# A change to a kernel

A Trainium2 kernel in Tile. Each change is traced through the code before it is run; then its result is given, and at the end why.

## The inputs

From the reference program:

~~~python
D_MODEL = 1024
BATCH = 1
SEQ = 512
DEPTH = 1
GLA_HEADS = 4
GLA_DK = 128
GLA_DV = 256
GLA_KEY = GLA_HEADS * GLA_DK
GLA_VAL = GLA_HEADS * GLA_DV
GLA_GATE_RANK = 16
GLA_GATE_NORM = 16.0
GLA_CHUNK = 64
SSM_INNER = 2 * D_MODEL
SSM_HEADDIM = 64
SSM_HEADS = SSM_INNER // SSM_HEADDIM
SSM_GROUPS = 4
SSM_HPG = SSM_HEADS // SSM_GROUPS
SSM_STATE = 128
SSM_CONV = 4
SSM_CHUNK = 128
SSM_BC = SSM_GROUPS * SSM_STATE
SSM_XBC = SSM_INNER + 2 * SSM_BC
FFN_HIDDEN = 2816
FFN_CONV = 3
PLE_DIM = 256
EPS = 1e-6
IN_SPLITS = (GLA_KEY, GLA_KEY, GLA_VAL, GLA_VAL, GLA_GATE_RANK,
             SSM_INNER, SSM_XBC, SSM_HEADS, D_MODEL, D_MODEL)
IN_WIDTH = sum(IN_SPLITS)
kernel_name = "hybrid_gla_ssd_gated_merge_block"
_first_inputs = setup_inputs
_narrow_inputs = setup_inputs
~~~

The reference program's inputs, by name, type and shape:

~~~text
x: float32 [1, 512, 1024]
p: float32 [1, 1, 512, 256]
mixer_norm: float32 [1, 1024]
w_in: float32 [1, 1024, 10288]
w_gla_gate: float32 [1, 16, 512]
b_gla_gate: float32 [1, 512]
gla_norm: float32 [1, 256]
w_ssm_conv: float32 [1, 4, 3072]
b_ssm_conv: float32 [1, 3072]
dt_bias: float32 [1, 32]
a_log: float32 [1, 32]
d_skip: float32 [1, 32]
ssm_norm: float32 [1, 2048]
w_branch_a: float32 [1, 1024, 1024]
w_branch_b: float32 [1, 2048, 1024]
w_out: float32 [1, 1024, 1024]
ffn_norm: float32 [1, 1024]
w_ffn_up: float32 [1, 1024, 5632]
w_ffn_conv: float32 [1, 3, 2816]
b_ffn_conv: float32 [1, 2816]
w_ffn_down: float32 [1, 2816, 1024]
ple_norm: float32 [1, 1024]
w_ple_gate: float32 [1, 1024, 1024]
w_ple_proj: float32 [1, 256, 1024]
final_norm: float32 [1024]
~~~

## The kernel

This version passes the check below. Parts that the changes do not touch are left out, as marked.

~~~python
from contextlib import ExitStack
import concourse.bass as bass
import concourse.tile as tile
from concourse import mybir
from concourse.masks import make_identity
from concourse._compat import with_exitstack
F32 = mybir.dt.float32
R = mybir.dt.float32r
AF = mybir.ActivationFunctionType
ALU = mybir.AluOpType
PSUM = bass.MemoryType.PSUM
P = 128
T = 512
NT = 4
D = 1024
KD = 8
EPS = 1e-6
GH = 4
GDV = 256
SG = 4
HPG = 8
FH = 2816
KF = FH // P
OFF_Q, OFF_K, OFF_V, OFF_G, OFF_ALR = 0, 512, 1024, 2048, 3072
OFF_Z = 3088
OFF_X = OFF_Z + 2048
OFF_DT = OFF_X + 3072
OFF_GA = OFF_DT + 32
OFF_GB = OFF_GA + 1024
TCARGS = dict(schedule_with_timeline_sim=True)
def f32(ap):
    return ap.bitcast(F32)
@with_exitstack
def tile_hybrid_block(
    ctx: ExitStack,
    tc: tile.TileContext,
    x,
    p,
    mixer_norm,
    w_in,
    w_gla_gate,
    d_skip,
    params,
    w_branch_a,
    w_branch_b,
    w_out,
    ffn_norm,
    w_ffn_up,
    w_ffn_down,
    ple_norm,
    w_ple_gate,
    w_ple_proj,
    final_norm,
    out,
):
    nc = tc.nc
    V, S, G, TE = nc.vector, nc.scalar, nc.gpsimd, nc.tensor
    cp = ctx.enter_context(tc.tile_pool(name="cp", bufs=1))
    wp = ctx.enter_context(tc.tile_pool(name="wp", bufs=1))
    hp = ctx.enter_context(tc.tile_pool(name="hp", bufs=1))
    rx = ctx.enter_context(ExitStack())
    rp = [rx.enter_context(tc.tile_pool(name="rp", bufs=1)), 2]
    pmm = ctx.enter_context(tc.tile_pool(name="pmm", bufs=1, space=PSUM))
    psm = ctx.enter_context(tc.tile_pool(name="psm", bufs=1, space=PSUM))
    def mm_ps(name):
        return pmm.tile([P, T], F32, tag="mm", name=name, bufs=4)
    def sm_ps(name):
        return psm.tile([P, T], F32, tag="sm", name=name, bufs=4)
    ident = cp.tile([P, P], F32, name="ident")
    make_identity(nc, ident)
    neghalf = cp.tile([P, 4], F32, name="neghalf")
    G.memset(neghalf, -0.5)
    cmask = cp.tile([P, P], F32, name="cmask")
    G.memset(cmask, 1.0)
    G.affine_select(
        out=cmask, in_=cmask, pattern=[[1, P]], compare_op=ALU.is_ge, fill=0.0,
        base=0, channel_multiplier=-1,
    )
    gmask = cp.tile([P, P], F32, name="gmask")
    G.memset(gmask, 1.0)
    G.affine_select(
        out=gmask, in_=gmask, pattern=[[1, P]], compare_op=ALU.is_ge, fill=0.0,
        base=0, channel_multiplier=-1,
    )
    G.memset(gmask[:64, 64:], 0.0)
    sel64 = cp.tile([64, 32], R, name="sel64")
    V.tensor_copy(sel64[0:32, :], ident[0:32, 0:32])
    V.tensor_copy(sel64[32:64, :], ident[32:64, 32:64])
    prm = cp.tile([P, 232], F32, name="prm")
    dsk = cp.tile([P, 32], F32, name="dsk")
    def load_params():
        nc.sync.dma_start(prm, params)
        nc.sync.dma_start(dsk, d_skip.to_broadcast([P, 32]))
    cw = prm[:, 0:96].rearrange("p (n k) -> p n k", k=4)
    cb = prm[:, 96:120]
    ssn = prm[:, 120:136]
    bga = prm[:, 136:140]
    gln = prm[:, 140:142]
    fw = prm[:, 142:208].rearrange("p (n k) -> p n k", k=3)
    fb = prm[:, 208:230]
    dtb = prm[:32, 230:231]
    alog = prm[:32, 231:232]
    def gain_bc(pool, name, src):
        t = pool.tile([P, D], F32, tag="gain", name=name, bufs=1)
        nc.sync.dma_start(t, src.to_broadcast([P, D]))
        return t
    nuid = [0]
    def uid():
        nuid[0] += 1
        return nuid[0]
    class ahead:
        def __init__(self, by=100000):
            self.by = by
        def __enter__(self):
            self.p = tc.cur_priority
            tc.cur_priority = self.p - self.by
        def __exit__(self, *a):
            tc.cur_priority = self.p
    def wload(parts, kt, ncols):
        raw = rp[0].tile([P, kt, ncols], F32, tag="raw", name=f"raw{uid()}", bufs=rp[1])
        c = 0
        for src in parts:
            n = src.shape[1]
            nc.sync.dma_start(
                raw[:, :, c : c + n], src.rearrange("(k p) n -> p k n", p=P)
            )
            c += n
        return raw
    def wsplit(raw, a, b, bufs=4, eng=V):
        u = uid()
        hi = wp.tile([P, a, b], R, tag="whi", name=f"whi{u}", bufs=bufs)
        lo = wp.tile([P, a, b], R, tag="wlo", name=f"wlo{u}", bufs=bufs)
        S.copy(hi, raw)
        eng.tensor_tensor(lo, raw, f32(hi), op=ALU.subtract)
        return hi, lo
    def mm3(ps, lh, ll, rh, rl, first, last):
        TE.matmul(ps, lhsT=lh, rhs=rh, start=first, stop=False)
        TE.matmul(ps, lhsT=lh, rhs=rl, start=False, stop=False)
        TE.matmul(ps, lhsT=ll, rhs=rh, start=False, stop=last)
    def proj_a(srcs, act, nk, emit, halves=False, raws=None):
        ah, al = act
        i = 0
# ... lines 143 to 163 left out
        while i < len(srcs):
# ... lines 165 to 185 left out
            i += n
    def proj_b(src, act, nk, emit, tail=False, split_last=False):
        pss = [mm_ps(f"pb{uid()}") for _ in range(NT)]
        ws = []
        for k0 in range(0, nk, 4):
            n = min(4, nk - k0)
            with ahead():
                raw = wload([src[k0 * P : (k0 + n) * P, :]], n, 512)
                for k1 in range(0, n, 2):
                    ws.append(wsplit(raw[:, k1 : k1 + 2, :], 2, 512))
# ... lines 196 to 214 left out
        if split_last:
# ... lines 216 to 218 left out
            for q in range(2):
                ps = pss[t][:, :256] if q == 0 else mm_ps(f"pb{uid()}")[:, :256]
                c = slice(256 * q, 256 * q + 256)
                for k in range(nk):
# ... lines 223 to 229 left out
    STEPS = (
# ... lines 231 to 238 left out
    def combine(pool, g2, ch, cl, j):
        t = pool.tile([P, 4, 256], F32, tag="cmb", name=f"cmb{uid()}", bufs=1)
        a1, a21, a22 = g2[:, :, :256], g2[:, 0, 256:], g2[:, 1, 256:]
        V.tensor_tensor(t[:, 0, :], a22, a21, op=ALU.subtract)
        V.tensor_tensor(t[:, 3, :], t[:, 0, :], a1[:, 0, :], op=ALU.add)
        V.tensor_tensor(t[:, 1, :], a1[:, 0, :], a21, op=ALU.subtract)
        V.tensor_tensor(t[:, 2, :], t[:, 3, :], a1[:, 1, :], op=ALU.subtract)
        for c, src in ((slice(0, 2), a1), (2, a22), (3, t[:, 0, :]), (slice(5, 7), t[:, 1:3, :])):
            S.copy(ch[:, c, j, :], src)
            V.tensor_tensor(cl[:, c, j, :], src, f32(ch[:, c, j, :]), op=ALU.subtract)
        S.activation(ch[:, 4, j, :], t[:, 3, :], AF.Copy, scale=-1.0)
        V.scalar_tensor_tensor(
            out=cl[:, 4, j, :], in0=t[:, 3, :], scalar=-1.0, in1=f32(ch[:, 4, j, :]),
            op0=ALU.mult, op1=ALU.subtract,
        )
    def weights(r, v, parts, kh):
        n = len(parts)
        if n < 3:
            raw = r[parts] = rp[0].tile([P, kh, 512], F32, tag="raw", name=f"raw{uid()}", bufs=rp[1])
            for i, q in enumerate(parts):
                blk = v[int(q[0]) - 1][:, :, 512 * int(q[1]) - 512 : 512 * int(q[1])]
                if i == 0:
                    nc.sync.dma_start(raw, blk)
                else:
                    nc.gpsimd.dma_start(raw, blk, accum_op=ALU.add)
# ... lines 264 to 270 left out
        return raw
    def strassen(src, ch, cl, kh, add):
        v = src.rearrange("(k two p) n -> two p k n", two=2, p=P)
        banks, r = {}, {}
        for n, (c, parts, b, th, h, sign) in enumerate(STEPS):
# ... lines 276 to 279 left out
            if new:
                banks[b] = [sm_ps(f"s{b}{uid()}") for _ in range(2)]
            for t in range(2):
                ps = banks[b][t]
                tok = slice(t * P, (t + 1) * P)
                for k in range(kh):
                    hi, lo = ws[k // 2]
                    a_h, a_l = ch[:, c, k, tok], cl[:, c, k, tok]
                    TE.matmul(ps, lhsT=a_h, rhs=hi[:, k % 2, :], start=new and k == 0, stop=False, skip_group_check=True)
                    TE.matmul(ps, lhsT=a_h, rhs=lo[:, k % 2, :], start=False, stop=False, skip_group_check=True)
                    TE.matmul(ps, lhsT=a_l, rhs=hi[:, k % 2, :], start=False, stop=k == kh - 1, skip_group_check=True)
                with ahead(50000):
                    add(2 * th + t, h, ps, sign, n)
            yield
    def rsqrt_mean(dst, ssq, inv, n):
        G.tensor_scalar(out=dst, in0=ssq, scalar1=inv, scalar2=EPS, op0=ALU.mult, op1=ALU.add)
        G.tensor_tensor(dst, dst, neghalf[:, :n], op=ALU.pow)
    class Norm:
        def __init__(self, pool, xt, name, tag="xn", bufs=2):
            self.x = [xt[:, :512], xt[:, 512:]]
            self.name = name
            xn = pool.tile([P, 2, 512], F32, tag=tag, name=name, bufs=bufs)
            self.xn = [xn[:, h, :] for h in range(2)]
            self.ss = cp.tile([P, 4], F32, tag="ss", name=name + "s", bufs=4)
            self.rs = cp.tile([P, 1], F32, tag="rs", name=name + "r", bufs=4)
            self.n = 0
        def square(self, h, a=0, b=512, eng=None):
            if eng is V:
                V.scalar_tensor_tensor(
                    out=self.xn[h][:, a:b], in0=self.x[h][:, a:b], scalar=1.0 / D, in1=self.x[h][:, a:b],
                    op0=ALU.mult, op1=ALU.mult, accum_out=self.ss[:, self.n : self.n + 1],
                )
            else:
                S.activation(self.xn[h][:, a:b], self.x[h][:, a:b], AF.Square, scale=D**-0.5, accum_out=self.ss[:, self.n : self.n + 1])
            self.n += 1
        def gather(self):
            n = self.n - 1
            V.tensor_scalar(
                out=self.ss[:, n : n + 1], in0=self.ss[:, n : n + 1],
                scalar1=EPS if n == 0 else self.ss[:, n - 1 : n], scalar2=None, op0=ALU.add,
            )
        def rstd(self):
            self.gather()
            G.tensor_tensor(self.rs, self.ss[:, self.n - 1 : self.n], neghalf[:, :1], op=ALU.pow)
        def scaled(self, gain, h):
            V.scalar_tensor_tensor(
                out=self.xn[h], in0=self.x[h], scalar=self.rs, in1=gain[:, 512 * h : 512 * h + 512],
                op0=ALU.mult, op1=ALU.mult,
            )
            return self.xn[h]
        def gained(self, gain, h):
            G.tensor_tensor(self.xn[h], self.x[h], gain[:, 512 * h : 512 * h + 512], op=ALU.mult)
        def scaled_gained(self, h, eng):
            if eng is V:
                V.tensor_scalar(out=self.xn[h], in0=self.xn[h], scalar1=self.rs, scalar2=None, op0=ALU.mult)
            else:
                S.activation(self.xn[h], self.xn[h], AF.Copy, scale=self.rs)
            return self.xn[h]
    def transpose_split(xn, dst, t, h, name):
        dh, dl = dst
        tok = slice(t * P, (t + 1) * P)
        ps = sm_ps(f"{name}{h}")
        for k in range(4):
            TE.transpose(ps[:, k * P : (k + 1) * P], xn[:, k * P : (k + 1) * P], ident)
        pv = ps.rearrange("p (k t) -> p k t", k=4)
        S.copy(dh[:, 4 * h : 4 * h + 4, tok], pv)
        V.tensor_tensor(
            dl[:, 4 * h : 4 * h + 4, tok], pv, f32(dh[:, 4 * h : 4 * h + 4, tok]), op=ALU.subtract
        )
    def norm_T(nm, gain, dst, t):
        nm.rstd()
        for h in range(2):
            transpose_split(nm.scaled(gain, h), dst, t, h, nm.name + "T")
    def new_hT(name):
        return (
            hp.tile([P, KD, T], R, tag="hTh", name=name + "h"),
            hp.tile([P, KD, T], R, tag="hTl", name=name + "l"),
        )
    hT = new_hT("h1")
    tiles0 = [16, 20, 0, 1]
    srcs0 = [w_in[:, OFF_X + ct * P : OFF_X + (ct + 1) * P] for ct in tiles0]
    with tc.tile_pool(name="xin", bufs=1, reuse_waits="tile") as xin:
        with ahead(200000):
            xts = [xin.tile([P, D], F32, name=f"xt{t}") for t in range(NT)]
            raw0 = [rp[0].tile([P, KD, 2 * P], F32, tag="raw", name=f"raw0_{i}", bufs=rp[1]) for i in range(2)]
            def load_x(t):
                nc.sync.dma_start(xts[t], x[t * P : (t + 1) * P, :])
            def load_w(i):
                nc.sync.dma_start(
                    raw0[i // 2][:, :, i % 2 * P : (i % 2 + 1) * P], srcs0[i].rearrange("(k p) n -> p k n", p=P)
                )
            load_x(0)
            g1 = gain_bc(xin, "g1", mixer_norm)
            load_x(1)
            load_w(0)
            load_x(2)
            load_w(1)
            load_x(3)
            load_w(2)
            load_w(3)
            nms = [Norm(xin, xts[t], f"xn{t}", bufs=4) for t in range(NT)]
            def sq(t):
                nms[t].square(0)
                nms[t].gather()
                nms[t].square(1, eng=V if t < 2 else None)
            def w0(i, eng=V):
                return wsplit(raw0[i // 2][:, :, i % 2 * P : (i % 2 + 1) * P], KD, P, eng=eng)
            sq(0)
            sq(1)
            norm_T(nms[0], g1, hT, 0)
            ws0 = [w0(0, G)]
            norm_T(nms[1], g1, hT, 1)
            for t in (2, 3):
                sq(t)
                ws0.append(w0(t - 1))
                for h in range(2):
                    nms[t].gained(g1, h)
                nms[t].rstd()
                for h in range(2):
                    transpose_split(nms[t].scaled_gained(h, V), hT, t, h, nms[t].name + "T")
            ws0.append(w0(3))
    load_params()
    mx = ctx.enter_context(ExitStack())
    ap_ = mx.enter_context(tc.tile_pool(name="accp", bufs=1, reuse_waits="tile"))
    accb = ap_.tile([P, KD, T], F32, name="accb")
    dx = ExitStack()
    dts = dx.enter_context(tc.tile_pool(name="dts", bufs=1, side="right"))
    alr = dts.tile([48, T], F32, name="alr")
    wgt = dts.tile([48, 512], F32, name="wgt")
    nc.sync.dma_start(wgt[32:48, :], w_gla_gate)
    qt = dts.tile([P, NT, P], F32, name="qt")
    ncsT = dts.tile([P, T], R, name="ncsT")
    cdb = dts.tile([P, NT, 32], F32, name="cdb")
    sx = ExitStack()
    sp = sx.enter_context(tc.tile_pool(name="sp", bufs=1, reuse_waits="tile"))
    sel = sp.tile([P, 2, HPG, P], R, name="sel")
    if True:
        pick = sp.tile([P, 2, P], F32, tag="S", name="pick", bufs=2)
        G.memset(pick, 0.0)
        for v in range(2):
            G.affine_select(
                out=pick[:, v, :], in_=pick[:, v, :], pattern=[[1, P]], compare_op=ALU.not_equal, fill=1.0,
                base=64 - 64 * v, channel_multiplier=-1,
            )
        G.memset(pick[64:65, 0, :64], 0.0)
        G.memset(pick[64:65, 0, 64:], 1.0)
        G.memset(pick[64:65, 1, :], 0.0)
        G.tensor_copy(sel[64:], pick[64:].unsqueeze(2).to_broadcast([64, 2, HPG, P]))
    def heads(ap, c0, g):
        return qt[:, c0, ap + 8 * g : ap + 8 * g + 8].unsqueeze(2).to_broadcast([P, 8, 64])
    def h8(ap):
        return ap.rearrange("p (j d) -> p j d", j=8)
    st = {}
    def ssd_tiles(g):
        Xg = sp.tile([P, NT, 512], F32, tag="Xg", name=f"Xg{g}", bufs=2)
        BT = sp.tile([P, T], F32, tag="BT", name=f"BT{g}", bufs=2)
        CT = sp.tile([P, T], F32, tag="CT", name=f"CT{g}", bufs=2)
        st.setdefault(g, {}).update(X=Xg, BT=BT, CT=CT)
    def ssd_proj(g, lo, hi, halves=False, raws=None):
        Xg, BT, CT = st[g]["X"], st[g]["BT"], st[g]["CT"]
        tiles = [16 + g, 20 + g] + [4 * g + i for i in range(4)]
        def emit(i, ps):
            i += lo
            ct = tiles[i]
            acc = sp.tile([P, T], F32, tag="acc", name=f"acc{ct}", bufs=2)
            S.activation(acc, ps, AF.Identity, scale=cw[:, ct, 3:4], bias=cb[:, ct : ct + 1])
            for s in (1, 2, 3):
                V.scalar_tensor_tensor(
                    out=acc[:, s:], in0=ps[:, : T - s], scalar=cw[:, ct, 3 - s : 4 - s], in1=acc[:, s:],
                    op0=ALU.mult, op1=ALU.add,
                )
            if i == 0:
                S.activation(BT, acc, AF.Silu)
            elif i == 1:
                S.activation(CT, acc, AF.Silu)
            else:
                S.activation(acc, acc, AF.Silu)
                pt = sm_ps(f"xt_{ct}")
                for c in range(NT):
                    TE.transpose(pt[:, c * P : (c + 1) * P], acc[:, c * P : (c + 1) * P], ident)
                S.copy(Xg[:, :, (i - 2) * P : (i - 1) * P], pt.rearrange("p (c d) -> p c d", c=NT))
        proj_a(
            [w_in[:, OFF_X + ct * P : OFF_X + (ct + 1) * P] for ct in tiles[lo:hi]], hT, KD, emit, halves, raws,
        )
    def ssd_z(g):
        sz = [sp.tile([P, 512], F32, tag="sz", name=f"sz{g}_{t}", bufs=4) for t in range(NT)]
        st.setdefault(g, {})["sz"] = sz
        proj_b(
            w_in[:, OFF_Z + 512 * g : OFF_Z + 512 * (g + 1)], hT, KD,
            lambda t, ps: S.activation(sz[t], ps, AF.Silu),
        )
    def ssd_pre(g):
        Xg, BT, CT = st[g]["X"], st[g]["BT"], st[g]["CT"]
        ps = sm_ps(f"bt{g}")
        for c in range(NT):
            TE.transpose(ps[:, c * P : (c + 1) * P], BT[:, c * P : (c + 1) * P], ident)
        Bt = sp.tile([P, NT, P], F32, tag="Bt", name=f"Btok{g}", bufs=1)
        S.copy(Bt, ps.rearrange("p (c n) -> p c n", c=NT))
        ps = sm_ps(f"sc{g}")
        for c in range(NT):
            cc = slice(c * P, (c + 1) * P)
            TE.matmul(ps[:, cc], lhsT=BT[:, cc], rhs=CT[:, cc], start=True, stop=True)
        sc = sp.tile([P, NT, P], F32, tag="sc", name=f"scm{g}", bufs=1)
        V.tensor_tensor(
            sc, ps.rearrange("p (c l) -> p c l", c=NT), cmask.unsqueeze(1).to_broadcast([P, NT, P]), op=ALU.mult
        )
        G.tensor_copy(
            sel[:64], sel64[:, 8 * g : 8 * g + 8].unsqueeze(1).unsqueeze(3).to_broadcast([64, 2, HPG, P])
        )
        Ls = [sp.tile([P, HPG, P], F32, tag="L", name=f"L{g}_{c}", bufs=4) for c in range(NT)]
        for j in range(HPG):
            h = 8 * g + j
            pb = sm_ps(f"bc{h}").rearrange("p (c v l) -> p c v l", c=NT, v=2)
            nv = ncsT.rearrange("p (c v l) -> p c v l", c=NT, v=2)
            for v in range(2):
                TE.matmul(pb[:, :, v, :], lhsT=sel[:, v, j, :], rhs=nv[:, :, v, :], start=True, stop=True)
            for c in range(NT):
                S.activation(
                    Ls[c][:, j, :].rearrange("p (v l) -> p v l", v=2), pb[:, c], AF.Exp, scale=-1.0,
                    bias=qt[:, c, 32 + h : 33 + h],
                )
        st[g].update(Bt=Bt, Ls=Ls, sc=sc)
    def ssd_core(g):
        Xg, CT, Bt, Ls, sc = (st[g][k] for k in ("X", "CT", "Bt", "Ls", "sc"))
        state = None
        if True:
            for c in range(NT):
                L = Ls[c]
                cc = slice(c * P, (c + 1) * P)
                V.tensor_tensor(L, L, sc[:, c : c + 1, :].to_broadcast([P, HPG, P]), op=ALU.mult)
                xdt = sp.tile([P, 512], F32, tag="xdt", name=f"xdt{g}_{c}", bufs=2)
                V.tensor_tensor(h8(xdt), h8(Xg[:, c, :]), heads(0, c, g), op=ALU.mult)
                po = None
                if c > 0:
                    po = sm_ps(f"yo{g}_{c}")
                    TE.matmul(po, lhsT=CT[:, cc], rhs=state, start=True, stop=True)
                py = sm_ps(f"yd{g}_{c}")
                for j in range(HPG):
                    TE.matmul(
                        py[:, j * 64 : (j + 1) * 64], lhsT=L[:, j, :], rhs=xdt[:, j * 64 : (j + 1) * 64],
                        start=True, stop=True,
                    )
                if c < NT - 1:
                    xdc = sp.tile([P, 512], F32, tag="xdc", name=f"xdc{g}_{c}", bufs=2)
                    G.tensor_tensor(h8(xdc), h8(Xg[:, c, :]), heads(96, c, g), op=ALU.mult)
                    pst = sm_ps(f"st{g}_{c}")
                    TE.matmul(pst, lhsT=Bt[:, c, :], rhs=xdc, start=True, stop=True)
                    ns = sp.tile([P, 512], F32, tag="S", name=f"S{g}_{c}", bufs=2)
                    if c == 0:
                        S.copy(ns, pst)
                    else:
                        G.tensor_tensor(
                            h8(ns), h8(state),
                            cdb[:, c, 8 * g : 8 * g + 8].unsqueeze(2).to_broadcast([P, 8, 64]), op=ALU.mult,
                        )
                        V.tensor_tensor(ns, ns, pst, op=ALU.add)
                G.tensor_tensor(
                    h8(Xg[:, c, :]), h8(Xg[:, c, :]),
                    dsk[:, 8 * g : 8 * g + 8].unsqueeze(2).to_broadcast([P, 8, 64]), op=ALU.mult,
                )
                V.tensor_tensor(Xg[:, c, :], Xg[:, c, :], py, op=ALU.add)
                if c > 0:
                    yt = sp.tile([P, 512], F32, tag="yt", name=f"yt{g}_{c}", bufs=2)
                    V.tensor_tensor(h8(yt), h8(po), heads(64, c, g), op=ALU.mult)
                    V.tensor_tensor(Xg[:, c, :], Xg[:, c, :], yt, op=ALU.add)
                if c < NT - 1:
                    state = ns
    def ssd_gate(g):
        Xg, sz = st[g]["X"], st[g]["sz"]
        ss = cp.tile([P, 4], F32, tag="ss4", name=f"yss{g}", bufs=2)
        rs = cp.tile([P, 4], F32, tag="rs4", name=f"yrs{g}", bufs=2)
        for c in range(NT):
            V.tensor_tensor(Xg[:, c, :], Xg[:, c, :], sz[c], op=ALU.mult)
            S.activation(sz[c], Xg[:, c, :], AF.Square, accum_out=ss[:, c : c + 1])
        rsqrt_mean(rs, ss, 1.0 / 512, 4)
        for c in range(NT):
            V.tensor_scalar(out=Xg[:, c, :], in0=Xg[:, c, :], scalar1=rs[:, c : c + 1], scalar2=None, op0=ALU.mult)
        obh = sp.tile([P, 4, T], R, tag="obh", name=f"obh{g}", bufs=1)
        obl = sp.tile([P, 4, T], R, tag="obl", name=f"obl{g}", bufs=1)
        for k in range(4):
            ps = sm_ps(f"ot{g}_{k}")
            for c in range(NT):
                TE.transpose(ps[:, c * P : (c + 1) * P], Xg[:, c, k * P : (k + 1) * P], ident)
            gcol = ssn[:, 4 * g + k : 4 * g + k + 1]
            S.activation(obh[:, k, :], ps, AF.Copy, scale=gcol)
            V.scalar_tensor_tensor(
                out=obl[:, k, :], in0=ps, scalar=gcol, in1=f32(obh[:, k, :]), op0=ALU.mult, op1=ALU.subtract
            )
        st[g]["ob"] = (obh, obl)
    def ssd_branch(g):
        def emit(n, ps):
            if g == 0:
                S.copy(accb[:, n, :], ps)
            else:
                V.tensor_tensor(accb[:, n, :], accb[:, n, :], ps, op=ALU.add)
        proj_a(
            [w_branch_b[512 * g : 512 * (g + 1), n * P : (n + 1) * P] for n in range(KD)],
            st[g]["ob"], 4, emit,
        )
    ssd_tiles(0)
    ssd_proj(0, 0, 4, True, ws0)
    if True:
        raw = wload([w_in[:, OFF_DT : OFF_DT + 32], w_in[:, OFF_ALR : OFF_ALR + 16]], KD, 48)
        dhi, dlo = wsplit(raw, KD, 48)
        ps = mm_ps("psdt")
        for k in range(KD):
            mm3(ps[:48, :], dhi[:, k, :], dlo[:, k, :], hT[0][:, k, :], hT[1][:, k, :], k == 0, k == KD - 1)
        S.copy(alr[32:48, :], ps[32:48, :])
        go = ahead(60000)
        go.__enter__()
        def tl(tag, name, rows=32):
            return sp.tile([rows, T], F32, tag=tag, name=name, bufs=2)
        xr, ab = tl("xdt", "dt_x"), tl("xdt", "dt_ab")
        s1, s2 = tl("xdc", "dt_s1"), tl("xdc", "dt_s2")
        qq, Q = tl("yt", "dt_q"), tl("yt", "dt_Q", P)
        smask = tl("S", "smask")
        G.memset(smask, 1.0)
        G.memset(smask.rearrange("p (c l) -> p c l", c=NT)[:, :, 0:1], 0.0)
        far = sp.tile([P, 64], F32, tag="S", name="far", bufs=2)
        G.memset(far, 2.0**100)
        G.affine_select(
            out=far, in_=far, pattern=[[-1, 64]], compare_op=ALU.is_ge, fill=0.0, base=-65, channel_multiplier=1,
        )
        G.memset(far[64:65, :], 2.0**100)
        G.tensor_copy(
            ncsT[64:, :].rearrange("p (c l) -> p c l", l=64), far[64:, :].unsqueeze(1).to_broadcast([64, 8, 64])
        )
        ae = cp.tile([32, 1], F32, name="ae")
        S.activation(ae, alog, AF.Exp)
        V.tensor_scalar(out=xr, in0=ps[:32, :], scalar1=dtb, scalar2=None, op0=ALU.add)
        V.scalar_tensor_tensor(out=ab, in0=xr, scalar=-1.0, in1=xr, op0=ALU.mult, op1=ALU.max)
        S.activation(ab, ab, AF.Exp, scale=-1.0)
        V.tensor_scalar(out=s1, in0=ab, scalar1=2.0, scalar2=None, op0=ALU.add)
        V.reciprocal(s1, s1)
        V.tensor_tensor(s1, ab, s1, op=ALU.mult)
        V.tensor_tensor(s2, s1, s1, op=ALU.mult)
        V.tensor_scalar(out=qq, in0=s2, scalar1=1.0 / 15.0, scalar2=None, op0=ALU.mult)
        for k in range(6, 0, -1):
            V.scalar_tensor_tensor(
                out=qq, in0=qq, scalar=1.0 / (2 * k + 1), in1=s2, op0=ALU.add, op1=ALU.mult
            )
        V.scalar_tensor_tensor(out=qq, in0=qq, scalar=1.0, in1=s1, op0=ALU.add, op1=ALU.mult)
        V.tensor_scalar(out=xr, in0=xr, scalar1=0.0, scalar2=None, op0=ALU.max)
        V.scalar_tensor_tensor(out=xr, in0=qq, scalar=2.0, in1=xr, op0=ALU.mult, op1=ALU.add)
        S.copy(Q[0:32, :], xr)
        V.tensor_scalar(out=s1, in0=xr, scalar1=ae, scalar2=None, op0=ALU.mult)
        V.tensor_tensor_scan(out=s2, data0=smask, data1=s1, initial=0.0, op0=ALU.mult, op1=ALU.add)
        S.copy(Q[32:64, :], s2)
        S.copy(ncsT[0:32, :], s2)
        V.tensor_tensor(ab, s2, f32(ncsT[0:32, :]), op=ALU.subtract)
        S.copy(ncsT[32:64, :], ab)
        S.activation(Q[64:96, :], s2, AF.Exp, scale=-1.0)
        s2v = s2.rearrange("p (c l) -> p c l", c=NT)
        V.tensor_tensor(
            s1.rearrange("p (c l) -> p c l", c=NT), s2v, s2v[:, :, P - 1 : P].to_broadcast([32, NT, P]),
            op=ALU.subtract,
        )
        S.activation(s1, s1, AF.Exp)
        V.tensor_tensor(qq, s1, xr, op=ALU.mult)
        S.copy(Q[96:128, :], qq)
        ps = sm_ps("psq")
        for c in range(NT):
            TE.transpose(ps[:, c * P : (c + 1) * P], Q[:, c * P : (c + 1) * P], ident)
        V.tensor_copy(qt, ps.rearrange("p (c q) -> p c q", c=NT))
        ps = sm_ps("pscd")
        TE.matmul(
            ps[:, : NT * 32], lhsT=ident[:, P - 1 : P].to_broadcast([P, P]), rhs=qt[:, :, 64:96],
            start=True, stop=True,
        )
        V.tensor_copy(cdb, ps[:, : NT * 32].rearrange("p (c h) -> p c h", c=NT))
        go.__exit__()
    ssd_pre(0)
    ssd_proj(0, 4, 6)
    for g in range(SG):
        ssd_core(g)
        ssd_z(g)
        if g > 0:
            ssd_branch(g - 1)
        if g + 1 < SG:
            ssd_tiles(g + 1)
            ssd_proj(g + 1, 0, 4)
        ssd_gate(g)
        if g + 1 < SG:
            ssd_pre(g + 1)
            ssd_proj(g + 1, 4, 6)
    base = tc.cur_priority
    tc.cur_priority = base + 1200
    ssd_branch(SG - 1)
    tc.cur_priority = base
    sx.close()
    gx = ExitStack()
    oap = gx.enter_context(tc.tile_pool(name="oap", bufs=1, reuse_waits="tile"))
    oah = oap.tile([P, KD, T], R, name="oah")
    oal = oap.tile([P, KD, T], R, name="oal")
    bcp = gx.enter_context(tc.tile_pool(name="bcp", bufs=1, reuse_waits="tile"))
    ggx = ExitStack()
    gp = ggx.enter_context(tc.tile_pool(name="gp", bufs=1, reuse_waits="tile"))
    gsm = gp.tile([P, T], F32, name="gsm")
    G.memset(gsm, 1.0)
    G.memset(gsm.rearrange("p (c l) -> p c l", c=8)[:, :, 0:1], 0.0)
    bcum = [bcp.tile([P, T], F32, tag="bc", name=f"bcum{h}", bufs=4) for h in range(GH)]
    v0 = gp.tile([P, NT, 512], F32, tag="v", name="v0", bufs=2)
    gtmp = []
    for h in range(GH):
        ps = sm_ps(f"gg{h}")
        TE.matmul(ps, lhsT=wgt[32:48, h * P : (h + 1) * P], rhs=alr[32:48, :], start=True, stop=True)
        bc = bcum[h]
        e = gp.tile([P, T], F32, tag=f"E{1 + h // 2}", name=f"ge{h}", bufs=2)
        bcol = bga[:, h : h + 1]
        V.tensor_scalar(out=e, in0=ps, scalar1=bcol, scalar2=None, op0=ALU.add)
        V.tensor_scalar(out=bc, in0=e, scalar1=0.0, scalar2=None, op0=ALU.min)
        V.scalar_tensor_tensor(out=e, in0=e, scalar=-1.0, in1=e, op0=ALU.mult, op1=ALU.max)
        S.activation(e, e, AF.Exp, scale=-1.0)
        gtmp.append(e)
    for h in range(GH):
        bc, e = bcum[h], gtmp[h]
        S.activation(e, e, AF.Ln, bias=1.0)
        V.tensor_tensor(e, bc, e, op=ALU.subtract)
        V.tensor_tensor_scan(out=bc, data0=gsm, data1=e, initial=0.0, op0=ALU.mult, op1=ALU.add)
    def c64(ap):
        return ap.rearrange("p (c l) -> p c l", c=8)
    def ev(ap, o):
        return ap.rearrange("p (c two l) -> p c two l", c=4, two=2)[:, :, o, :]
    def gla_pair_proj(hp2):
        qk = [None] * 4
        ex = []
        for hh in range(2):
            h = 2 * hp2 + hh
            bc = bcum[h]
            E1 = gp.tile([P, T], F32, tag="E1", name=f"E1_{h}", bufs=2)
            E2 = gp.tile([P, T], F32, tag="E2", name=f"E2_{h}", bufs=2)
            E3 = gp.tile([P, T], F32, tag="E3", name=f"E3_{h}", bufs=2)
            S.activation(E1, bc, AF.Exp, scale=1.0 / 16.0)
            S.activation(E2, bc, AF.Exp, scale=-1.0 / 16.0)
            V.tensor_tensor(c64(E3), c64(bc)[:, :, 63:64].to_broadcast([P, 8, 64]), c64(bc), op=ALU.subtract)
            S.activation(E3, E3, AF.Exp, scale=1.0 / 16.0)
            ex.append((E1, E2, E3))
        def emit(i, ps):
            hh = i % 2
            h = 2 * hp2 + hh
            E1, E2, E3 = ex[hh]
            if i < 2:
                V.scalar_tensor_tensor(
                    out=E1, in0=ps, scalar=float(P) ** -0.5, in1=E1, op0=ALU.mult, op1=ALU.mult
                )
            else:
                V.tensor_tensor(E2, ps, E2, op=ALU.mult)
                V.tensor_tensor(E3, ps, E3, op=ALU.mult)
        dec = []
        for hh in range(2):
            h = 2 * hp2 + hh
            dc = gp.tile([P, 8], F32, tag="dc", name=f"dc{h}", bufs=2)
            V.tensor_copy(dc, c64(ex[hh][0])[:, :, 63])
            d2 = gp.tile([P, 4], F32, tag="d2", name=f"d2{h}", bufs=2)
# ... lines 734 to 736 left out
        v = v0 if hp2 == 0 else gp.tile([P, NT, 512], F32, tag="v", name=f"v{hp2}", bufs=2)
        sg = gp.tile([P, NT, 512], F32, tag="sg", name=f"sg{hp2}", bufs=1)
        proj_b(
            w_in[:, OFF_V + 512 * hp2 : OFF_V + 512 * (hp2 + 1)], hT, KD,
            lambda t, ps: S.copy(v[:, t, :], ps),
        )
        c0 = hp2 * 256
# ... lines 744 to 752 left out
    def gla_core(h, ex, dec, v, sg):
# ... lines 754 to 756 left out
        vc = slice(hh * 256, hh * 256 + 256)
        ps = sm_ps(f"att{h}")
        pc = sm_ps(f"atc{h}")
        for pp in range(4):
            cc = slice(pp * P, (pp + 1) * P)
            TE.matmul(ps[:, cc], lhsT=ktl[:, cc], rhs=qtl[:, cc], start=True, stop=True)
            TE.matmul(
                pc[:64, pp * 64 : (pp + 1) * 64], lhsT=kpr[:, pp * P : pp * P + 64],
                rhs=qtl[:, pp * P + 64 : (pp + 1) * P], start=True, stop=True,
            )
        att = gp.tile([P, 4, P], F32, tag="att", name=f"attT{h}", bufs=1)
        V.tensor_tensor(
            att, ps.rearrange("p (c l) -> p c l", c=4), gmask.unsqueeze(1).to_broadcast([P, 4, P]), op=ALU.mult
        )
        S.copy(att[:64, :, 64:], pc[:64, :256].rearrange("p (c l) -> p c l", c=4))
        qi = gp.tile([P, T], F32, tag="qi", name=f"qi{h}", bufs=1)
        S.copy(ev(qi, 0), ev(qtl, 0))
        V.tensor_tensor(ev(qi, 1), ev(qtl, 1), dv[:, :, 0:1].to_broadcast([P, 4, 64]), op=ALU.mult)
        ks = gp.tile([P, T], F32, tag="ks", name=f"ks{h}", bufs=1)
        S.copy(ev(ks, 1), ev(kpr, 1))
        V.tensor_tensor(ev(ks, 0), ev(kpr, 0), dv[:, :, 1:2].to_broadcast([P, 4, 64]), op=ALU.mult)
        ps = sm_ps(f"kst{h}")
        for pp in range(4):
            cc = slice(pp * P, (pp + 1) * P)
            TE.transpose(ps[:, cc], ks[:, cc], ident)
        kt_ = gp.tile([P, 4, P], F32, tag="kst", name=f"kstok{h}", bufs=1)
        S.copy(kt_, ps.rearrange("p (c d) -> p c d", c=4))
        on = gp.tile([P, 4, 256], F32, tag="on", name=f"on{h}", bufs=1)
        state = None
        for p2 in range(2):
            po = sm_ps(f"o{h}_{p2}")
            ss = cp.tile([P, 2], F32, tag="ss2", name=f"oss{h}_{p2}", bufs=2)
            rs = cp.tile([P, 2], F32, tag="rs2", name=f"ors{h}_{p2}", bufs=2)
            for pi in range(2):
                pp = 2 * p2 + pi
                o = po[:, pi * 256 : (pi + 1) * 256]
                TE.matmul(o, lhsT=att[:, pp, :], rhs=v[:, pp, vc], start=True, stop=pp == 0)
                if pp > 0:
                    TE.matmul(o, lhsT=qi[:, pp * P : (pp + 1) * P], rhs=state, start=False, stop=True)
                if pp < 3:
                    pu = sm_ps(f"u{h}_{pp}")
                    TE.matmul(pu[:, :256], lhsT=kt_[:, pp, :], rhs=v[:, pp, vc], start=True, stop=True)
                    ns = gp.tile([P, 256], F32, tag="gS", name=f"gS{h}_{pp}", bufs=2)
                    if pp == 0:
                        S.copy(ns, pu[:, :256])
                    else:
                        V.scalar_tensor_tensor(
# ... lines 804 to 815 left out
        for f in range(2):
            ps = sm_ps(f"oaT{h}_{f}")
            for pp in range(4):
                TE.transpose(ps[:, pp * P : (pp + 1) * P], on[:, pp, f * P : (f + 1) * P], ident)
            k = 2 * h + f
            S.activation(oah[:, k, :], ps, AF.Copy, scale=gln[:, f : f + 1])
            V.scalar_tensor_tensor(
                out=oal[:, k, :], in0=ps, scalar=gln[:, f : f + 1], in1=f32(oah[:, k, :]),
                op0=ALU.mult, op1=ALU.subtract,
            )
    a0 = gla_pair_proj(0)
# ... lines 827 to 833 left out
    mtp = gx.enter_context(tc.tile_pool(name="mtp", bufs=1, reuse_waits="tile"))
    mth = mtp.tile([P, KD, T], R, name="mth")
    mtl = mtp.tile([P, KD, T], R, name="mtl")
    gates = {}
    def gate_pair(n0):
        def emit(i, ps):
            n, ab = n0 + i % 2, i // 2
            pool, tag = (mtp, "sg") if n0 % 4 else (bcp, "bc")
            s = pool.tile([P, T], F32, tag=tag, name=f"sgt{ab}_{n}", bufs=4)
            S.activation(s, ps, AF.Sigmoid)
            if ab == 1:
                G.tensor_tensor(s, s, accb[:, n, :], op=ALU.mult)
            gates[ab, n] = s
        proj_a(
            [w_in[:, o + (n0 + i) * P : o + (n0 + i + 1) * P] for o in (OFF_GA, OFF_GB) for i in range(2)],
            hT, KD, emit,
        )
    def branch_pair(n0):
        def emit(i, ps):
            n = n0 + i
            s = gates[0, n]
            V.tensor_tensor(s, s, ps, op=ALU.mult)
            V.tensor_tensor(s, s, gates[1, n], op=ALU.add)
            S.copy(mth[:, n, :], s)
            V.tensor_tensor(mtl[:, n, :], s, f32(mth[:, n, :]), op=ALU.subtract)
        proj_a([w_branch_a[:, (n0 + i) * P : (n0 + i + 1) * P] for i in range(2)], (oah, oal), KD, emit)
    gate_pair(0)
# ... lines 861 to 867 left out
    x2p = ctx.enter_context(tc.tile_pool(name="x2p", bufs=1, side="right", reuse_waits="tile"))
    x2 = [x2p.tile([P, D], F32, name=f"x2_{t}") for t in range(NT)]
    for t in range(NT):
        nc.scalar.dma_start(x2[t], x[t * P : (t + 1) * P, :])
    lnp = ctx.enter_context(tc.tile_pool(name="lnp", bufs=1, side="right", reuse_waits="tile"))
    xnp = gx.enter_context(tc.tile_pool(name="xnp", bufs=1, side="right", reuse_waits="tile"))
    g2 = gain_bc(lnp, "g2", ffn_norm)
    h2 = new_hT("h2")
    def residual(nm, h, after=None):
        cols = slice(h * 512, (h + 1) * 512)
        def emit(t, ps):
            V.tensor_tensor(x2[t][:, cols], x2[t][:, cols], ps, op=ALU.add)
            if h == 1:
                n = Norm(xnp, x2[t], f"{nm}{t}")
                n.square(0)
                n.gather()
                n.square(1)
                after(n, t)
        return emit
# ... lines 887 to 895 left out
    rp[:] = fx.enter_context(tc.tile_pool(name="rp2", bufs=1, reuse_waits="tile")), 5
    fax = ExitStack()
    cmp = fax.enter_context(tc.tile_pool(name="cmp", bufs=1, reuse_waits="tile"))
    ch = cmp.tile([P, 7, 4, 256], R, name="ch")
    cl = cmp.tile([P, 7, 4, 256], R, name="cl")
    acts, done = {}, [0]
    def comb(j):
        combine(cmp, acts[2 * j], ch, cl, j % 4)
    def up_emit_for(n0):
        def emit(i, ps):
            n = n0 + i % 2
            if i == 0:
                acts[n0] = cmp.tile([P, 2, T], F32, tag="g2", name=f"g2_{n0}", bufs=5)
            acc = acts[n0][:, i % 2, :]
            if i < 2:
                S.activation(acc, ps, AF.Identity, scale=fw[:, n, 2:3], bias=fb[:, n : n + 1])
                for s in (1, 2):
                    V.scalar_tensor_tensor(
# ... lines 914 to 922 left out
    def up(j):
        n0 = 2 * j
        proj_a(
            [w_ffn_up[:, o + (n0 + i) * P : o + (n0 + i + 1) * P] for o in (0, FH) for i in range(2)],
            h2, KD, up_emit_for(n0), n0 == 0,
        )
    nms = {}
    def down(q):
        kh = min(4, KF // 2 - 4 * q)
        last = 4 * q + kh == KF // 2
        def add(t, h, ps, sign, n):
            xs = x2[t][:, h * 512 : (h + 1) * 512]
            V.tensor_tensor(xs, xs, ps, op=ALU.add if sign > 0 else ALU.subtract)
            if not last:
                return
            if n in (3, 5):
                nms[t] = Norm(cmp, x2[t], f"x3n{t}", "g2", 5)
                nms[t].square(1)
                nms[t].gather()
            elif n in (4, 6):
                nms[t].square(0)
                norm_T(nms[t], g3, h3, t)
        return strassen(w_ffn_down[1024 * q : 1024 * q + 256 * kh, :], ch, cl, kh, add)
    def run(d, n):
        for _ in range(n):
            next(d)
    def over(q):
        done[0] = q + 1
        with ahead(50000):
            for j in sorted(acts):
                if j // 8 == q + 1:
                    comb(j // 2)
# ... lines 955 to 969 left out
    pt = rp[0].tile([P, NT, 256], F32, tag="raw", name="pt", bufs=rp[1])
    nc.sync.dma_start(pt, p.rearrange("(t q) d -> q t d", q=P))
    pTh, pTl = (cmp.tile([P, 2, T], R, tag="g2", name=f"pT{c}", bufs=5) for c in "hl")
    for k in range(2):
        ps = sm_ps(f"pT{k}")
        for t in range(NT):
            TE.transpose(ps[:, t * P : (t + 1) * P], pt[:, t, k * P : (k + 1) * P], ident)
        S.copy(pTh[:, k, :], ps)
        V.tensor_tensor(pTl[:, k, :], ps, f32(pTh[:, k, :]), op=ALU.subtract)
    up(10)
    h3 = new_hT("h3")
# ... lines 981 to 983 left out
    pjs = [rp[0].tile([P, 4, 512], F32, tag="raw", name=f"pj{i}", bufs=rp[1]) for i in range(2)]
    pj = [[pjs[t // 2][:, 2 * (t % 2) + h, :] for h in range(2)] for t in range(NT)]
    for t in range(NT):
        S.copy(pj[t][0], held[t])
    proj_b(w_ple_proj[:, 512:], (pTh, pTl), 2, lambda t, ps: S.copy(pj[t][1], ps))
    fax.close()
    gtp = fx.enter_context(tc.tile_pool(name="gtp", bufs=1, reuse_waits="tile"))
    def piece(name, dt=F32):
        return gtp.tile([P, T], dt, tag="g", name=name, bufs=24)
    g4 = gain_bc(lnp, "g4", final_norm)
    fin = [None] * NT
    def add_gated(t, h, a, b, ps):
# ... lines 996 to 999 left out
        V.tensor_tensor(xs, xs, s, op=ALU.add)
# ... lines 1001 to 1007 left out
        elif b == 512:
            fin[t].rstd()
            rows = out[t * P : (t + 1) * P, :]
            nc.sync.dma_start(rows[:, 512:], fin[t].scaled(g4, 1))
            nc.scalar.dma_start(rows[:, :512], fin[t].scaled_gained(0, S))
    for h in range(2):
# ... lines 1014 to 1052 left out
def kernel(**inputs):
# ... lines 1054 to 1058 left out
    for name, a in _layout(inputs).items():
        arrays[f"in_{name}_dram"] = a
        args.append(
            nc.dram_tensor(f"in_{name}_dram", a.shape, mybir.dt.from_np(a.dtype), kind="ExternalInput").ap()
        )
    args.append(nc.dram_tensor("out_0_dram", (T, D), F32, kind="ExternalOutput").ap())
# ... lines 1065 to 1069 left out
~~~

## The check

Each version is built for the chip and then run in the instruction-level simulator with its race detector on. The run must end, and the outputs must be finite and agree with the reference within bounds. A version can fail by a data race, a semaphore race, a deadlock, NaN or inf, wrong values, a read of memory that it has not written, or a refusal by the build. The simulator fills memory that was never written with NaN and refuses most reads of bytes that still belong to an earlier tile. Tile gives a tile its slot at its first write; tiles of one tag take their slots in the order in which the code first writes them, while other ready work may be reordered; a deadlock over slots is found when the kernel is built.

## Change 1, to the kernel above

~~~diff
--- before.py
+++ after.py
@@ -83,9 +83,6 @@
         base=0, channel_multiplier=-1,
     )
     G.memset(gmask[:64, 64:], 0.0)
-    sel64 = cp.tile([64, 32], R, name="sel64")
-    V.tensor_copy(sel64[0:32, :], ident[0:32, 0:32])
-    V.tensor_copy(sel64[32:64, :], ident[32:64, 32:64])
     prm = cp.tile([P, 232], F32, name="prm")
     dsk = cp.tile([P, 32], F32, name="dsk")
     def load_params():
@@ -408,23 +405,11 @@
     wgt = dts.tile([48, 512], F32, name="wgt")
     nc.sync.dma_start(wgt[32:48, :], w_gla_gate)
     qt = dts.tile([P, NT, P], F32, name="qt")
-    ncsT = dts.tile([P, T], R, name="ncsT")
+    dram = ctx.enter_context(tc.tile_pool(name="dram", bufs=1, space=bass.MemoryType.DRAM))
+    ncsd = dram.tile([NT, 32, P], F32, name="ncsd")
     cdb = dts.tile([P, NT, 32], F32, name="cdb")
     sx = ExitStack()
     sp = sx.enter_context(tc.tile_pool(name="sp", bufs=1, reuse_waits="tile"))
-    sel = sp.tile([P, 2, HPG, P], R, name="sel")
-    if True:
-        pick = sp.tile([P, 2, P], F32, tag="S", name="pick", bufs=2)
-        G.memset(pick, 0.0)
-        for v in range(2):
-            G.affine_select(
-                out=pick[:, v, :], in_=pick[:, v, :], pattern=[[1, P]], compare_op=ALU.not_equal, fill=1.0,
-                base=64 - 64 * v, channel_multiplier=-1,
-            )
-        G.memset(pick[64:65, 0, :64], 0.0)
-        G.memset(pick[64:65, 0, 64:], 1.0)
-        G.memset(pick[64:65, 1, :], 0.0)
-        G.tensor_copy(sel[64:], pick[64:].unsqueeze(2).to_broadcast([64, 2, HPG, P]))
     def heads(ap, c0, g):
         return qt[:, c0, ap + 8 * g : ap + 8 * g + 8].unsqueeze(2).to_broadcast([P, 8, 64])
     def h8(ap):
@@ -483,20 +468,16 @@
         V.tensor_tensor(
             sc, ps.rearrange("p (c l) -> p c l", c=NT), cmask.unsqueeze(1).to_broadcast([P, NT, P]), op=ALU.mult
         )
-        G.tensor_copy(
-            sel[:64], sel64[:, 8 * g : 8 * g + 8].unsqueeze(1).unsqueeze(3).to_broadcast([64, 2, HPG, P])
-        )
         Ls = [sp.tile([P, HPG, P], F32, tag="L", name=f"L{g}_{c}", bufs=4) for c in range(NT)]
-        for j in range(HPG):
-            h = 8 * g + j
-            pb = sm_ps(f"bc{h}").rearrange("p (c v l) -> p c v l", c=NT, v=2)
-            nv = ncsT.rearrange("p (c v l) -> p c v l", c=NT, v=2)
-            for v in range(2):
-                TE.matmul(pb[:, :, v, :], lhsT=sel[:, v, j, :], rhs=nv[:, :, v, :], start=True, stop=True)
-            for c in range(NT):
+        for c in range(NT):
+            src = ncsd[c : c + 1, 8 * g : 8 * g + 8, :].rearrange("c h l -> c (h l)").to_broadcast([P, HPG * P])
+            nc.sync.dma_start(Ls[c].rearrange("p h l -> p (h l)"), src)
+            own = qt[:, c, 32 + 8 * g : 40 + 8 * g].unsqueeze(2).to_broadcast([P, HPG, P])
+            G.tensor_tensor(Ls[c], Ls[c], own, op=ALU.max)
+            for j in range(HPG):
+                h = 8 * g + j
                 S.activation(
-                    Ls[c][:, j, :].rearrange("p (v l) -> p v l", v=2), pb[:, c], AF.Exp, scale=-1.0,
-                    bias=qt[:, c, 32 + h : 33 + h],
+                    Ls[c][:, j, :], Ls[c][:, j, :], AF.Exp, scale=-1.0, bias=qt[:, c, 32 + h : 33 + h],
                 )
         st[g].update(Bt=Bt, Ls=Ls, sc=sc)
     def ssd_core(g):
@@ -595,15 +576,6 @@
         smask = tl("S", "smask")
         G.memset(smask, 1.0)
         G.memset(smask.rearrange("p (c l) -> p c l", c=NT)[:, :, 0:1], 0.0)
-        far = sp.tile([P, 64], F32, tag="S", name="far", bufs=2)
-        G.memset(far, 2.0**100)
-        G.affine_select(
-            out=far, in_=far, pattern=[[-1, 64]], compare_op=ALU.is_ge, fill=0.0, base=-65, channel_multiplier=1,
-        )
-        G.memset(far[64:65, :], 2.0**100)
-        G.tensor_copy(
-            ncsT[64:, :].rearrange("p (c l) -> p c l", l=64), far[64:, :].unsqueeze(1).to_broadcast([64, 8, 64])
-        )
         ae = cp.tile([32, 1], F32, name="ae")
         S.activation(ae, alog, AF.Exp)
         V.tensor_scalar(out=xr, in0=ps[:32, :], scalar1=dtb, scalar2=None, op0=ALU.add)
@@ -625,9 +597,8 @@
         V.tensor_scalar(out=s1, in0=xr, scalar1=ae, scalar2=None, op0=ALU.mult)
         V.tensor_tensor_scan(out=s2, data0=smask, data1=s1, initial=0.0, op0=ALU.mult, op1=ALU.add)
         S.copy(Q[32:64, :], s2)
-        S.copy(ncsT[0:32, :], s2)
-        V.tensor_tensor(ab, s2, f32(ncsT[0:32, :]), op=ALU.subtract)
-        S.copy(ncsT[32:64, :], ab)
+        for c in range(NT):
+            nc.scalar.dma_start(ncsd[c], s2[:, c * P : (c + 1) * P])
         S.activation(Q[64:96, :], s2, AF.Exp, scale=-1.0)
         s2v = s2.rearrange("p (c l) -> p c l", c=NT)
         V.tensor_tensor(
~~~

### Trace

1. The hunks, in order.
- Hunk 1 drops `sel64` ([64,32] float32r, pool cp) and its two Vector copies from `ident`.
- Hunk 2 drops `ncsT` ([128,512]) from dts, adds a DRAM pool with `ncsd` [4,32,128] F32, and drops `sel` and its `pick` builder (tag "S").
- Hunk 3, in `ssd_pre`, drops the copy into `sel[:64]`, the eight `pb` banks (tag "sm") and their 16 matmuls. Four broadcast DMAs now fill `Ls[c]`, a GpSimd max runs in place, and the exponential runs in place.
- Hunk 4 drops `far` (tag "S") and the copy into `ncsT[64:]`.
- Hunk 5 drops the hi/lo split of `s2` and adds four scalar-queue DMAs from `s2` into `ncsd[c]`.

2. Do the removed names have remaining readers? `sel64` was read only by the removed copy into `sel`. `sel` and `ncsT` were read only by the removed matmuls, and `far` and `pick` fed only those. `ab` was rewritten with the residue of `s2` only to feed `ncsT[32:64]`; its remaining uses are `V.tensor_tensor(s1, ab, s1, op=ALU.mult)` and earlier. No printed line still reads a removed name. The left-out parts are not guessed at.

3. The shape of the DRAM write. `s2` is `tl("xdc", ...)`, so [32,512] F32. For c=0 the source is `s2[:, 0:128]` and the target `ncsd[0]` is [32,128]; for c=3 the source is `s2[:, 384:512]`, target `ncsd[3]`. Four writes of 16 KiB cover all 64 KiB of `ncsd`, each element once. There is no cast, so the scalar queue (HWDGE) is legal.

4. The shape of the read. For g=0, c=0: `ncsd[0:1, 0:8, :]` is [1,8,128]; h has step 128 and l has step 1, so `(h l)` merges to a contiguous [1,1024]. It is broadcast to [128,1024]. The destination `Ls[0]` viewed as `p (h l)` is [128,1024] with contiguous rows. For g=3, c=3 heads 24 to 31 are read, the last of 32, so the read stays in bounds. A repeated source is allowed: the Trainium skill's DMA page says that only a destination must name each element once.

5. Is the read of `ncsd` ordered after its write? The write is issued from scalar and the read from sync, and the skill's DMA page says that queues do not order such a pair; only the completion semaphore does. `ncsd` is a tile from a pool in DRAM space, and both sides access it through that tile, so the read-after-write dependency is recorded and gets a semaphore wait. Program order supports it: the writes stand before `ssd_pre(0)`. The `ahead(60000)` block alters priority only and removes no edge.

6. Is `s2` overwritten while its DMAs still read it? After the writes, `S.activation(Q[64:96, :], s2, ...)` and the subtraction into `s1` only read `s2`. Its "xdc" slot (two slots: `s1`, `s2`) goes next to `xdc0_0` and `xdc0_1`, written by GpSimd in `ssd_core(0)`. The release of `s2` depends on every accessor, the four DMAs included.

7. Reuse of the "L" slots. There are four slots and four tiles per group. For g=0 the DMA makes the first write of each. For g=1 the DMA into `Ls[0]` needs the slot of `L0_0`, whose last readers are the `yd0_0` matmuls; these come in `ssd_core(0)`, written before `ssd_pre(1)`. Could the waiting DMA on sync block weight loads that `ssd_core(0)` needs? Its operands include `X`, `CT`, `Bt`, `Ls` and `sc`; `X` comes from `ssd_proj(0, 4, 6)`, earlier in the code. No cycle follows from these lines.

8. The GpSimd operation. Both inputs and the output are in SBUF: `Ls[c]` is [128,8,128] and `own` is `qt[:, c, 32+8g:40+8g]` broadcast from [128,8,1] to [128,8,128]. PSUM is not touched. The output covers exactly the first input, element for element, so running in place is sound. The order from DMA to GpSimd to Scalar is a chain of tile dependencies on `Ls[c]`. `qt` is written by `V.tensor_copy(qt, ...)` before `ssd_pre(0)`.

9. The values. `Q[32:64]` holds `s2`, so `qt[s, c, 32+h]` is the cumulative sum a(s), with token s on the partition. `Ls[c][s, j, l]` starts as a(l). After max and exp it is exp(a(s) - max(a(l), a(s))). `s1` is softplus output times exp(alog), so a does not fall within a chunk. For l >= s the result is exp(a(s) - a(l)), the wanted decay. For l < s the maximum is a(s) and the result is exp(0) = 1.

10. Does that 1 leak? The old code pushed part of the triangle to zero with `far`. Here `V.tensor_tensor(L, L, sc..., op=ALU.mult)` multiplies by `sc`, already multiplied by `cmask`, which keeps l - s >= 0 and is 0.0 elsewhere. So 1 times 0 closes it. The exponent never exceeds 0, so no overflow arises.

11. Precision. The old path carried a(l) as a float32r pair; the new one carries plain F32. The bias is the same `qt` column. A rounding gap between `qt` and `ncsd` at l = s only shifts an exponent near zero.

12. Pools and removed waits. The SBUF pools only shrink: `sel` was 8 KiB per partition and `ncsT` 2 KiB, with `sel64` gone as well; `ncsd` takes no SBUF. Tag "S" loses `pick` and `far`; `smask` and then the state tiles keep two slots. The "sm" tag loses eight claims per group, and no surviving "sm" tile relied on them. The DRAM pool enters `ctx` after `mx`, so it outlives an early close of `accp`, but it lies in another memory and does not sit on that stack's bytes.

13. Forecast. No fault was found. The riskiest new access is the sync-queue broadcast of `ncsd` after the scalar-queue write; it is closed by `ncsd` being a pool tile accessed on both sides. The masked triangle is closed by the product with `sc`. What stays uncertain is how the builder treats a DRAM pool entered on `ctx` at that place. A pass is expected.

Verdict before the run: it passes the check (chance of passing: 86 in 100).

### Result

The version was refused by the build.

~~~text
AssertionError: tensor_tensor on nc.gpsimd: max with in0 dt.float32, in1 dt.float32 and out dt.float32 has no Pool-engine datapath: with a floating-point out the Pool engine runs only pow, or add, subtract and mult on floating-point inputs (neuron-cc: NCC_IBIR766 "the Pool engine only supports pow/add/subtract/mult for float TensorTensor", or NCC_IXCG966 / NCC_IXCG083 when in0 is a 32- or 64-bit integer); use nc.vector.tensor_tensor
  line 1037, in kernel: tile_hybrid_block(tc, *args)
  line 622, in tile_hybrid_block: ssd_pre(0)
  line 476, in ssd_pre: G.tensor_tensor(Ls[c], Ls[c], own, op=ALU.max)
~~~

## Trying a fix

The build refuses `G.tensor_tensor(Ls[c], Ls[c], own, op=ALU.max)`, reached from `ssd_pre(0)`: with float32 inputs and output the Pool engine's tensor_tensor runs only pow, add, subtract and mult. The change brought this line in to cap a(l) at a(s) before the exponential. `Ls[c]` and `own`, a broadcast of `qt`, are both F32 in SBUF, so neither the shapes nor the memory is at fault, only the engine for this operation. A repair can supply the same maximum on an engine that has it. The Vector engine is the one the message names, and the kernel already uses max there, in the line that builds `ab`. Dropping the maximum would let the exponent grow positive above the diagonal. The other printed GpSimd `tensor_tensor` lines use mult or pow, so the slip occurs once.

~~~diff
--- before.py
+++ after.py
@@ -474,5 +474,5 @@
             nc.sync.dma_start(Ls[c].rearrange("p h l -> p (h l)"), src)
             own = qt[:, c, 32 + 8 * g : 40 + 8 * g].unsqueeze(2).to_broadcast([P, HPG, P])
-            G.tensor_tensor(Ls[c], Ls[c], own, op=ALU.max)
+            V.tensor_tensor(Ls[c], Ls[c], own, op=ALU.max)
             for j in range(HPG):
                 h = 8 * g + j
~~~

Vector accepts max on two float32 SBUF operands, and both start at partition 0, so no quadrant mismatch arises. Operands, shapes and dependencies stay as they were, and no space is added. The first refusal hid everything after it: the DRAM tile's broadcast read, the order of its writes and reads, and the placing of the DRAM pool are still untested. The values follow the trace's steps 9 and 10. A pass is likely. Chance of passing: 82 in 100.

The patched version passed the check.

The run confirms the cure: the same maximum runs on Vector; its GpSimd placement is given up, the round trip through `ncsd` kept. The patched version was not run on a chip. Three wordings are false. "cap a(l) at a(s)": max raises a(l) to at least a(s). "above the diagonal": l < s lies below it, with s the row. "use mult or pow": `w0(0, G)` also runs `ALU.subtract` on GpSimd.

## Why change 1 failed

The rule is the build's own: with a floating-point output, a Pool `tensor_tensor` runs only pow, or add, subtract and mult on floating-point inputs, so a floating-point maximum has no datapath there. It comes from the message alone; for elementwise add, mul and max on a tile the Trainium skill's GPSIMD page points to VectorE, with speed as the reason. Before the change no such op was needed: the matmuls wrote `pb`, and `far` closed the triangle.

On a chip. The build refuses this version, so no program exists and nothing reaches a chip.

The trace in hindsight. Step 8 went wrong. It says "Both inputs and the output are in SBUF" and "PSUM is not touched", then turns to aliasing and dependencies. Memory was checked and the ALU op was not: that Pool can run `max` on F32 was assumed.

The printed code gave a warning but no proof. Before the change, the printed `G.tensor_tensor` calls use only `ALU.mult` and `ALU.pow`, and `wsplit` called with `G` uses `ALU.subtract`, while each printed float maximum sits on Vector, for example `V.tensor_scalar(out=xr, ..., op0=ALU.max)`. A new op on that engine needed the build's rule.

Step 13 placed the remaining doubt on the DRAM pool, which the patched version keeps and passes with. Step 9's "a does not fall within a chunk" holds, since softplus and `exp(alog)` are not negative. Step 12's figures recount: `sel` is 2·8·128·4 = 8192 bytes per partition and `ncsT` 2048.

Three smaller slips had no effect. Step 2 says that `ncsT` was read only by the removed matmuls, but the removed `V.tensor_tensor(ab, s2, f32(ncsT[0:32, :]), op=ALU.subtract)` read it too. Step 7 takes `X` from `ssd_proj(0, 4, 6)`, but that call fills only half of it; `ssd_proj(0, 0, 4, True, ws0)`, also earlier, fills the other half. Step 10 says that the old code pushed part of the triangle to zero, but `pick` and `far` together added 2^100 wherever l < s, which is the whole triangle that `cmask` masks.

To carry over. When a change adds a GpSimd `tensor_tensor`, check the ALU op against the operand dtypes as well as the memory: by the build's message, with a floating-point output Pool runs only pow, or add, subtract and mult on floating-point inputs, so an F32 `max` is refused.
